# A change to a kernel

A Trainium2 kernel in Tile. Each change is traced through the code before it is run; then its result is given, and at the end why.

## The inputs

From the reference program:

~~~python
D_MODEL = 1024
BATCH = 1
SEQ = 2048
DEPTH = 1
HEAD_DIM = 64
N_HEADS_A = 8
N_KV_A = 2
N_HEADS_B = 8
N_KV_B = 2
WIDTH_A = N_HEADS_A * HEAD_DIM
WIDTH_B = N_HEADS_B * HEAD_DIM
MIX_WIDTH = WIDTH_A + WIDTH_B
Q_BLOCK = 128
WINDOW = 128
GRID_W = 64
ROPE_THETA = 10000.0
EPS = 1e-6
D_FF = ((8 * D_MODEL + 3 * 256 - 1) // (3 * 256)) * 256
IN_COLS = (N_HEADS_A + 2 * N_KV_A + N_HEADS_B + 2 * N_KV_B) * HEAD_DIM
SPLITS = tuple(int(s) for s in np.cumsum([WIDTH_A, N_KV_A * HEAD_DIM, N_KV_A * HEAD_DIM,
                                           WIDTH_B, N_KV_B * HEAD_DIM])[:])
kernel_name = "hybrid_axial_global_windowed_sink_gqa_encoder"
_drawn_inputs = setup_inputs
def setup_inputs(seed: int = 0) -> dict:
    key = jax.random.key(seed)
    ks = jax.random.split(key, 16)
    f32 = jnp.float32
    def gain(k, n):
        return 1.0 + 0.05 * jax.random.normal(k, (DEPTH, n), f32)
    def dense(k, fan_in, fan_out):
        return jax.random.normal(k, (DEPTH, fan_in, fan_out), f32) * fan_in ** -0.5
    return {
        "x": jax.random.normal(ks[0], (BATCH, SEQ, D_MODEL), f32),
        "norm_mix_pre": gain(ks[1], D_MODEL),
        "w_in": dense(ks[2], D_MODEL, IN_COLS),
        "q_norm_a": gain(ks[3], HEAD_DIM),
        "k_norm_a": gain(ks[4], HEAD_DIM),
        "sink_b": 0.5 * jax.random.normal(ks[5], (DEPTH, N_HEADS_B), f32),
        "group_norm_a": gain(ks[6], WIDTH_A),
        "group_norm_b": gain(ks[7], WIDTH_B),
        "w_out": dense(ks[8], MIX_WIDTH, D_MODEL),
        "norm_mix_post": gain(ks[9], D_MODEL),
        "norm_ffn_pre": gain(ks[10], D_MODEL),
        "w_gate": dense(ks[11], D_MODEL, D_FF),
        "w_up": dense(ks[12], D_MODEL, D_FF),
        "w_down": dense(ks[13], D_FF, D_MODEL),
        "norm_ffn_post": gain(ks[14], D_MODEL),
    }
def setup_inputs(seed=0):
    import zlib
    import numpy as np
    out = dict(_drawn_inputs(seed))
    spreads = {}
    factors = {'sink_b': 8.0}
    for name, (base, spread) in spreads.items():
        noise = np.random.default_rng([zlib.crc32(name.encode()), seed]).standard_normal(out[name].shape)
        drawn = base * np.exp(spread * noise) if base else spread * noise
        out[name] = __import__('jax').numpy.asarray(drawn.astype(out[name].dtype))
    for name, factor in factors.items():
        out[name] = (out[name] * factor).astype(out[name].dtype)
    return out
~~~

## The kernel

This version passes the check below. Parts that the changes do not touch are left out, as marked.

~~~python
from contextlib import ExitStack
import numpy as np
import concourse.bass as bass
import concourse.tile as tile
from concourse import mybir
from concourse.masks import make_identity
from concourse._compat import with_exitstack
F32 = mybir.dt.float32
F32R = mybir.dt.float32r
AF = mybir.ActivationFunctionType
ALU = mybir.AluOpType
AX = mybir.AxisListType
PSUM = bass.MemoryType.PSUM
DRAM = bass.MemoryType.DRAM
P = 128
S = 2048
D = 1024
NT = S // P
NK = D // P
HD = 64
DFF = 2816
NFF = DFF // P
CH = 512
NCH = S // CH
TPC = CH // P
EPS = 1e-6
SAFE_SCORE = 40.0
AHEAD = 3
LATE = 2
HP = 0
GAP = 400
LAG = AHEAD + LATE + 7
POOL_KT = tuple(k for k in range(NT) if k not in (7, 14, 15))
DVE_HI = ()
PREP_NS = 500
P1W = 18000
MX_NS = 200
TAILW = 18000
KV_NS = 3500
ES_ROW = 96
B0 = 432
BLAG = 2
PB = 2
GU_ORDER = (1, 6, 2, 7, 5, 4, 3)
FX_P = (1, 6)
W_BUFS = 5
WD_BUFS = 18
TAIL = 3
XR = 3
def f32(ap):
    return ap.bitcast(F32)
def r32(ap):
    return ap.bitcast(F32R)
ROWS = (slice(0, HD), slice(HD, P))
def mix(*streams):
    live = [[0.0, total, gen] for total, gen in streams]
    while live:
        s = min(live, key=lambda e: e[0] / e[1])
        try:
            s[0] += next(s[2])
        except StopIteration:
            live.remove(s)
def chain(*gens):
    for g in gens:
        yield from g
class Layer:
    def __init__(self, ctx, tc, ins, out):
# ... lines 68 to 71 left out
        dram = ctx.enter_context(tc.tile_pool(name="dram", bufs=1, space=DRAM))
        def scratch(name, shape, n):
            return [dram.tile(shape, F32, name=f"{name}{i}") for i in range(n)]
# ... lines 75 to 85 left out
        cp = ctx.enter_context(tc.tile_pool(name="const", bufs=1))
        self.sm = ctx.enter_context(tc.tile_pool(name="small", bufs=3))
        self.ident = cp.tile([P, P], F32, name="ident")
        make_identity(nc, self.ident)
        self.z1 = cp.tile([P, P], F32R, name="z1")
        nc.vector.memset(f32(self.z1)[:, 0:HD], 0.0)
        nc.vector.memset(f32(self.z1)[:, HD:P], 1.0)
        self.ones2 = cp.tile([P, 2], F32, name="ones2")
        nc.vector.memset(self.ones2, 1.0)
        self.mhalf = cp.tile([P, 16], F32, name="mhalf")
        nc.vector.memset(self.mhalf, -0.5)
        self.sink_b = cp.tile([P, 8], F32, name="sink_b")
        self.sink_c = cp.tile([8, 1], F32, name="sink_c")
        self.flag = cp.tile([1, 1], mybir.dt.int32, name="flag")
        self.gg = cp.tile([P, 8], F32, name="gg")
        self.gpre = cp.tile([P, NK], F32, name="gpre")
        self.gf = cp.tile([P, NK], F32, name="gf")
    def pool(self, name, bufs=1, side="left", psum=False):
        kw = {"space": PSUM} if psum else {}
        c = ExitStack()
        p = c.enter_context(self.tc.tile_pool(name=name, bufs=bufs, side=side, reuse_waits="tile", **kw))
        return p, c.close
    def load(self, dst, src, eng=None):
        (eng or self.nc.sync).dma_start(out=dst, in_=src)
    def bcast_row(self, dst, src):
        self.load(dst, src.partition_broadcast(P))
    def rsqrt(self, out, ssq, n, w):
        nc = self.nc
        ms = self.sm.tile([P, 16], F32, tag="ms", name="ms")
        nc.vector.tensor_scalar(ms[:, :w], ssq, 1.0 / n, EPS, op0=ALU.mult, op1=ALU.add)
        nc.gpsimd.tensor_tensor(out, ms[:, :w], self.mhalf[:, :w], op=ALU.pow)
    def bank(self, pool, tag, bufs=1):
        return pool.tile([P, 512], F32, tag=tag, bufs=bufs, name=tag)
    def mm_bank(self):
        return self.bank(self.ps, "mm", 3)
    def run(self):
        nc, tc = self.nc, self.tc
        self.ps, close_ps = self.pool("ps", psum=True)
        self.bp, close_b = self.pool("bp", 2)
        ps_p, close_pp = self.pool("ps_p", psum=True, side="right")
        self.ps_p = ps_p
        self.wp, close_wp = self.pool("wp", 2)
        self.wq, close_wq = self.pool("wq", 1, side="right")
        self.load(self.gpre, self.i["norm_mix_pre"].rearrange("(k p) -> p k", p=P))
        self.xts, self.pre, self.nat = {}, {}, {}
# ... lines 131 to 136 left out
        for g in (self.prep(0), self.prep(1)):
            for _ in g:
                pass
        mix((2 * 15552, self.proj((0, 1))), (24000, self.wait(20000, self.prep(2))))
        for t in range(2, NT):
            b = []
            last = t == NT - 1
            if t == 2:
                b += [self.heads(0), self.late_rope(1), self.heads(1)]
            else:
                if t >= 3 and not last:
                    b += [self.battn(t - 3), self.bfin(t - 3)]
                b += [self.heads(t - 1)]
            b += [self.prep(t + 1)] if t + 1 < NT else []
            if not last:
                b += [self.bmax(t - 2)]
            mix((15552, self.proj((t,))), (P1W, chain(*b)))
        close_wq()
        close_pp()
        close_kv = self.open_kv()
        self.load_kv(0)
        b = [self.battn(NT - 4), self.bfin(NT - 4), self.bmax(NT - 3), self.battn(NT - 3), self.bfin(NT - 3),
             self.heads(NT - 1)]
        for _ in chain(*b):
            pass
        close_wp()
        close_a = self.open_a(False)
        tail = chain(self.bmax(NT - 2), self.battn(NT - 2), self.bfin(NT - 2),
                     self.bmax(NT - 1), self.battn(NT - 1), self.bfin(NT - 1))
        mix((TAILW, tail), (36000, self.take(32 + LAG)), (36000, self.rest_kv()))
        close_b()
        self.rest(close_a, close_kv, close_ps)
        reg = nc.values_load(self.flag[0:1, 0:1], min_val=0, max_val=1)
        with tc.If(reg > 0):
            self.general()
    def general(self):
        self.ps, close_ps = self.pool("ps", psum=True)
        close_kv = self.open_kv()
        for q in range(NT // 4):
            self.load_kv(q)
        close_a = self.open_a(True)
        self.shifts()
        for _ in self.take(32 + LAG):
            pass
        self.rest(close_a, close_kv, close_ps)
    def open_a(self, general):
        self.shifted = general
        self.ap, close_a = self.pool("ap", 2, side="right")
        self.ps_a, self.close_pa = self.pool("ps_a", psum=True, side="right")
        self.stream = self.attn()
        self.unit = 0
        return close_a
    def rest(self, close_a, close_kv, close_ps):
        self.op, close_op = self.pool("op", 2)
        self.load_w_out()
        self.ffn_consts(self.op)
        early = {6 + (i * 8) // 8: i for i in range(8)}
        for t in range(1, NT):
            side = [self.outproj(t - 1)]
            if t in early:
                side.append(self.ffn_prep(early[t], lambda: self.op.tile([P, D], F32, tag="xr", bufs=XR, name="xr"),
                                          lambda: self.bank(self.ps_a, "ow")))
            mix((33000, self.take(32 * t + 32 + LAG)), (11300 + 9 * GAP + 8 * PREP_NS * (len(side) - 1), chain(*side)))
        for _ in self.take(1 << 30):
            pass
        close_a()
        close_kv()
        close_ps()
        self.wg = self.i["w_gate"].rearrange("(k p) n -> p k n", p=P)
        self.wu = self.i["w_up"].rearrange("(k p) n -> p k n", p=P)
        self.fx, close_fx = self.pool("fx", side="right")
        self.ps_g, close_g = self.pool("ps_g", psum=True)
        self.ngu = 0
        for _ in self.outproj(NT - 1):
            pass
        close_op()
        self.close_pa()
        self.fl, close_fl = self.pool("fl")
        self.ps_h, close_h = self.pool("ps_h", psum=True, side="right")
        self.ffn_consts(self.fl)
        NJ = NFF // 2
        for c in range(2):
            X = {}
            def sweep(c=c, X=X):
                for j in range(NJ):
                    yield from self.gate_up(c, j, X, j == 0)
            if c == 0:
                prep = chain(*(self.ffn_prep(t, self.st, self.gu_bank) for t in range(8, NT)))
                mix((NJ * 56 * 648, sweep()), (8 * 9 * PREP_NS, self.wait(3000, prep)))
            else:
                for _ in sweep():
                    pass
        close_fl()
        close_fx()
        self.fd, close_fd = self.pool("fd", side="right")
        self.gfp = self.fd.tile([P, D], F32, tag="gfp", bufs=1, name="gfp")
        self.bcast_row(self.gfp, self.i["norm_ffn_post"])
        self.down()
        close_fd()
        close_h()
        close_g()
    def wait(self, ns, gen):
        yield ns
        yield from gen
    def small_consts(self):
        nc = self.nc
        gains = self.sm.tile([1, 2, HD], F32, tag="gains", bufs=1, name="gains")
        big = self.sm.tile([1, 4], F32, tag="big", bufs=1, name="big")
# ... lines 245 to 258 left out
    def b_consts(self):
        nc, bp = self.nc, self.bp
        self.G = self.wp.tile([P, 2, 2, HD], F32, tag="G", bufs=1, name="G")
# ... lines 262 to 266 left out
        self.band = bp.tile([P, 3 * P], F32, tag="band", bufs=1, name="band")
# ... lines 268 to 272 left out
        self.VB = [bp.tile([P, 2, 2, P], F32R, tag=f"VB{r}", bufs=1, name=f"VB{r}") for r in range(self.NR)]
        self.K2B = [bp.tile([HD + 1, 2, P], F32R, tag=f"K2B{r}", bufs=1, name=f"K2B{r}") for r in range(self.NR)]
# ... lines 275 to 278 left out
        self.va = [self.wp.tile([P, 2, 192], F32R, tag=f"va{r}", bufs=1, name=f"va{r}") for r in range(1)]
        self.K2A = [self.wp.tile([HD + 1, 2, P], F32R, tag=f"K2A{r}", bufs=1, name=f"K2A{r}") for r in range(1)]
# ... lines 281 to 284 left out
    def load_w_in(self, k0, k1):
        nc, wp = self.nc, self.wp
        w_in = self.i["w_in"].rearrange("(k p) n -> p k n", p=P)
        if k0 == 0:
            self.w_hi = self.wq.tile([P, NK, 1536], F32R, tag="w_hi", bufs=1, name="w_hi")
            self.w_lo = self.wq.tile([P, NK, 1536], F32R, tag="w_lo", bufs=1, name="w_lo")
        for k in range(k0, k1):
            for n in range(3):
                raw = self.bp.tile([P, 512], F32, tag=("pf", "ph", "pl")[n], bufs=(2, PB, PB)[n], name="wraw")
                if n < 2:
# ... lines 295 to 297 left out
                    srcs = [raw[:, g * 256:(g + 1) * 256].rearrange("p (q d) -> p q d", d=HD) for g in range(2)]
                else:
                    self.load(raw.rearrange("p (a c) -> p a c", a=2),
                              w_in[:, k].rearrange("p (a c) -> p a c", a=2)[:, :, 512:768])
# ... lines 302 to 307 left out
    def load_x(self, t):
        if t < NT and t not in self.xts:
            if t == 1:
                x_t = self.wp.tile([P, 2, 640], F32, tag="nat", bufs=1, name="x_t")
                x_t = x_t.rearrange("p a b -> p (a b)")[:, 0:D]
            else:
                x_t = self.wp.tile([P, D], F32, tag="x", bufs=1, name="x_t")
            self.load(x_t, self.i["x"][t * P:(t + 1) * P, :])
            self.xts[t] = x_t
    def prep(self, t):
# ... lines 318 to 320 left out
        tab = wp.tile([P, 4, HD], F32, tag="tab", name="tab")
        self.load(tab, self.i["rope"][t * P:(t + 1) * P])
        hl = []
        for h in range(2):
            tp = self.bank(self.ps, "oo", 2) if t == 2 else self.mm_bank()
            for k in range(4):
                nc.tensor.transpose(out=tp[:, k * P:(k + 1) * P],
                                    in_=x_t[:, (h * 4 + k) * P:(h * 4 + k + 1) * P], identity=self.ident)
            xh = wp.tile([P, 4, P], F32R, tag="xh", bufs=4, name="xh")
            xl = wp.tile([P, 4, P], F32R, tag="xl", bufs=4, name="xl")
# ... lines 331 to 335 left out
        ssq = sm.tile([P, 1], F32, tag="ssq", name="ssq")
        nc.scalar.activation(x_t, x_t, AF.Square, accum_out=ssq)
        rstd = sm.tile([P, 2], F32, tag="rstd", name="rstd")
        self.rsqrt(rstd[:, 0:1], ssq, D, 1)
        nc.vector.tensor_scalar(rstd[:, 1:2], rstd[:, 0:1], 0.125, None, op0=ALU.mult)
        TA = wp.tile([P, 2, 2, HD], F32, tag="TA", bufs=2, name="TA")
# ... lines 342 to 344 left out
    def proj(self, tiles):
        nc = self.nc
        pq = {}
        for j, t in enumerate(tiles):
            pq[t] = [self.bank(self.ps_p, "pp", 3) if j == 0 else self.mm_bank() for _ in range(3)]
        for k in range(NK):
            for j, (wn, first, last) in enumerate(((0, True, False), (1, False, False), (0, False, True))):
                w = (self.w_hi, self.w_lo)[wn]
                for t in tiles:
                    lhs = self.pre[t][0][k // 4][j // 2][:, k % 4, :]
                    for n in range(3):
                        nc.tensor.matmul(pq[t][n], lhsT=lhs, rhs=w[:, k, n * 512:(n + 1) * 512],
                                         start=(k == 0 and first), stop=(k == NK - 1 and last))
                    yield 648
        for j, t in enumerate(tiles):
            self.evac(t, pq[t])
            if j == 0:
                self.rope(t)
    def evac(self, t, pq):
        nc = self.nc
        rstd = self.pre[t][1]
        nat = self.wp.tile([P, 2, 640], F32, tag="nat", bufs=1, name="nat")
        kv = pq[2].rearrange("p (a b) -> p a b", a=2)
# ... lines 368 to 378 left out
    def late_rope(self, t):
        self.rope(t)
        return
        yield
    def rope(self, t):
# ... lines 384 to 388 left out
        sq = wp.tile([P, 640], F32, tag="rs", bufs=1, name="sq")
        nc.scalar.activation(sq, a, AF.Square)
        ss = sm.tile([P, 10], F32, tag="ss", name="ss")
        nc.vector.tensor_reduce(ss, sq.rearrange("p (h d) -> p h d", d=HD), axis=AX.X, op=ALU.add)
        f = sm.tile([P, 10], F32, tag="f", name="f")
        self.rsqrt(f, ss, HD, 10)
        res = []
        for grp in (1, 0):
# ... lines 397 to 399 left out
            rc = wp.tile([P, 640], F32, tag=f"rc{grp}", bufs=1, name="rc")
            rs = wp.tile([P, 640], F32, tag="rs", bufs=1, name="rs")
            rc3 = rc.rearrange("p (h d) -> p h d", d=HD)
            rs3 = rs.rearrange("p (h d) -> p h d", d=HD)
            if grp == 0:
                parts = ((slice(0, 8), TA[:, 0, 0, :], TA[:, 0, 1, :]), (slice(8, 10), TA[:, 1, 0, :], TA[:, 1, 1, :]))
            else:
                parts = ((slice(0, 10), tab[:, 2, :], tab[:, 3, :]),)
            for hs, C, Sn in parts:
# ... lines 409 to 412 left out
                nc.vector.tensor_tensor(rs3[:, hs, 32:64], src[:, hs, 0:32],
                                        Sn[:, 32:64].unsqueeze(1).broadcast_to([P, n, 32]), op=ALU.mult)
            nc.vector.tensor_tensor(rc, rc, rs, op=ALU.add)
            res.append(rc3)
        self.roped = res[::-1]
    def heads(self, t):
        nc, wp, bp = self.nc, self.wp, self.bp
        ra, rb = self.roped
        RA = wp.tile([P, 2, 512], F32R, tag="RA", bufs=1, name="RA")
        RB = bp.tile([P, 2, 512], F32R, tag="RB", bufs=3, name="RB")
        tk = self.mm_bank()[:, 0:2 * P].rearrange("p (a c) -> p a c", a=2)
        for j, src in ((1, rb), (0, ra)):
            nc.tensor.transpose(out=tk[:, j, :], in_=src[:, 8:10, :].rearrange("p h d -> p (h d)"),
                                identity=self.ident)
        K1A = wp.tile([P, 2, P], F32R, tag="K1A", bufs=1, name="K1A")
        K2A = self.K2A[0]
        k2b = self.K2B[t % self.NR]
        dst = []
        for s in ((t - 4) // 4, t // 4, (t + 4) // 4):
            pos = t - (4 * s - 1)
            if 0 <= s < NT // 4 and 0 <= pos < 6:
                if s not in self.K1B:
                    self.K1B[s] = bp.tile([P, 2, 6 * P], F32R, tag="K1B", bufs=2, name="K1B")
                dst.append(self.K1B[s][:, :, pos * P:(pos + 1) * P])
        for g in range(2):
            for h in range(2):
                for d in dst:
                    nc.scalar.activation(d[ROWS[h], g, :], tk[ROWS[g], 1, :], AF.Copy)
                nc.scalar.activation(K1A[ROWS[h], g, :], tk[ROWS[g], 0, :], AF.Copy)
            nc.vector.tensor_tensor(k2b[0:HD, g, :], tk[ROWS[g], 1, :], f32(dst[0])[ROWS[g], g, :], op=ALU.subtract)
            nc.vector.tensor_tensor(K2A[0:HD, g, :], tk[ROWS[g], 0, :], f32(K1A)[ROWS[g], g, :], op=ALU.subtract)
        self.load(self.K1D[t // 4][t % 4], f32(K1A))
        self.load(self.K2D[t // 4][t % 4], f32(K2A))
        yield 218
        for src, R in ((rb, RB), (ra, RA)):
            tp = self.mm_bank()
            for p in range(4):
                nc.tensor.transpose(out=tp[:, p * P:(p + 1) * P],
                                    in_=src[:, 2 * p:2 * p + 2, :].rearrange("p h d -> p (h d)"), identity=self.ident)
            for g in range(2):
                nc.scalar.activation(R[ROWS[g], g, :], tp[ROWS[g]], AF.Copy)
                nc.vector.tensor_tensor(R[ROWS[1 - g], g, :], tp[ROWS[g]], f32(R)[ROWS[g], g, :], op=ALU.subtract)
            yield 436
        self.load(self.QA[t], f32(RA))
        self.RB[t] = RB
    def kwin(self, t, kb):
        pos = kb - (4 * (t // 4) - 1)
        return self.K1B[t // 4][:, :, pos * P:(pos + 1) * P]
    def bmax(self, t):
        nc, bp, sm = self.nc, self.bp, self.sm
        RB = self.RB[t]
        R2 = bp.tile([ES_ROW + 2, 2, 512], F32R, tag="R2B", bufs=1, name="R2B")
        for g in range(2):
            self.load(f32(R2)[0:HD, g, :], f32(RB)[ROWS[g], g, :])
        self.R2B[t] = R2
        lo = 1 if t == 0 else 0
        hi = 2 if t == NT - 1 else 3
        n = (hi - lo) * P
        s0 = (t % 4 + lo) * P
        seg = self.K1B[t // 4]
        mx = sm.tile([P, 8], F32, tag="mx", name="mx")
        for h in range(8):
            g, p = h // 4, h % 4
            sc = self.mm_bank()
            nc.tensor.matmul(sc[:, 0:n], lhsT=RB[:, g, p * P:(p + 1) * P], rhs=seg[:, g, s0:s0 + n],
                             start=True, stop=True)
            nc.vector.tensor_tensor_reduce(out=sc[:, 0:n], in0=sc[:, 0:n], in1=self.band[:, lo * P:hi * P],
                                           op0=ALU.add, op1=ALU.max, scale=1.0, scalar=-3.0e38,
                                           accum_out=mx[:, h:h + 1])
            yield 163
        nc.vector.tensor_tensor(mx, mx, self.sink_b, op=ALU.max)
        yield MX_NS
        tp = self.mm_bank()
        nc.tensor.transpose(out=tp[0:8, 0:P], in_=mx, identity=self.ident)
        mr = bp.tile([8, P], F32R, tag="mr", bufs=1, name="mr")
        nc.scalar.activation(mr, tp[0:8, 0:P], AF.Copy, scale=-1.0)
        es = bp.tile([8, P], F32, tag="es", bufs=1, name="es")
        nc.scalar.activation(es, f32(mr), AF.Exp, bias=self.sink_c)
        eh = bp.tile([8, 2, P], F32R, tag="eh", bufs=1, name="eh")
        nc.scalar.activation(eh[:, 0, :], es, AF.Copy)
        nc.vector.tensor_tensor(eh[:, 1, :], es, f32(eh)[:, 0, :], op=ALU.subtract)
        self.load(f32(R2)[HD:HD + 1].rearrange("o g (p c) -> o (g p) c", p=4), f32(mr))
        for j in range(2):
            self.load(f32(R2)[ES_ROW + j:ES_ROW + j + 1].rearrange("o g (p c) -> o (g p) c", p=4), f32(eh)[:, j, :])
        yield 109
    def battn(self, t):
        nc, bp = self.nc, self.bp
        RB, R2 = self.RB.pop(t), self.R2B.pop(t)
        kbs = [kb for kb in (t - 1, t, t + 1) if 0 <= kb < NT]
        units = [(g, kb) for g in range(2) for kb in kbs]
        oT = bp.tile([P, 512], F32, tag="oT", bufs=1, name="oT")
        den = bp.tile([P, 512], F32, tag="den", bufs=1, name="den")
        pend, O = {}, {}
        for u in range(len(units) + BLAG):
            if u < len(units):
                g, kb = units[u]
                sc = self.mm_bank()
                nc.tensor.matmul(sc, lhsT=self.kwin(t, kb)[:, g, :], rhs=RB[:, g, :], start=True, stop=False)
                nc.tensor.matmul(sc, lhsT=self.K2B[kb % self.NR][:, g, :], rhs=R2[0:HD + 1, g, :], start=False, stop=True)
                pf = bp.tile([P, 512], F32, tag="pf", bufs=2, name="pf")
                nc.scalar.activation(pf, sc, AF.Exp)
                if kb != t:
                    sg = 1 if kb > t else -1
                    pv = pf.rearrange("p (h c) -> p h c", h=4)
                    nc.gpsimd.affine_select(out=pv, in_=pv, pattern=[[0, 4], [sg, P]], compare_op=ALU.is_ge,
                                            fill=0.0, base=0, channel_multiplier=-sg)
                ph = bp.tile([P, 512], F32R, tag="ph", bufs=PB, name="ph")
                pl = bp.tile([P, 512], F32R, tag="pl", bufs=PB, name="pl")
                nc.scalar.activation(ph, pf, AF.Copy)
                nc.vector.tensor_tensor(pl, pf, f32(ph), op=ALU.subtract)
                pend[u] = ph, pl
                yield 432 if u >= BLAG else B0
            if u >= BLAG:
                g, kb = units[u - BLAG]
                ph, pl = pend.pop(u - BLAG)
                f, l = kb == kbs[0], kb == kbs[-1]
                if f:
                    O[g] = self.bank(self.ps, "oo", 2)
                V = self.VB[kb % self.NR]
                nc.tensor.matmul(O[g], lhsT=V[:, g, 0, :], rhs=ph, start=f, stop=False)
                nc.tensor.matmul(O[g], lhsT=V[:, g, 1, :], rhs=ph, start=False, stop=False)
                nc.tensor.matmul(O[g], lhsT=V[:, g, 0, :], rhs=pl, start=False, stop=False)
                if l:
                    nc.tensor.matmul(O[g], lhsT=self.z1[ES_ROW:ES_ROW + 2, :], rhs=R2[ES_ROW:ES_ROW + 2, g, :],
                                     start=False, stop=True)
                    nc.scalar.activation(den[ROWS[g]], O[g][HD:P], AF.Copy)
                    nc.scalar.activation(oT[ROWS[g]], O[g][0:HD], AF.Copy)
                yield 648
        self.bend = oT, den
    def bfin(self, t):
        oT, den = self.bend
        for j in range(4):
            self.normalize(oT, den, j)
            yield 200
        self.load(self.OB[t], oT)
    def open_kv(self):
        self.kv, close_kv = self.pool("kv", 2, side="right")
        ap = self.kv
        self.K1 = ap.tile([P, NT, 2, P], F32R, tag="K1", bufs=1, name="K1")
        self.K2 = ap.tile([HD + 1, NT, 2, P], F32R, tag="K2", bufs=1, name="K2")
        self.V = ap.tile([P, NT, 2, 192], F32R, tag="V", bufs=1, name="V")
        self.qt, self.fin = {}, {}
        self.nxy, self.ns = 0, 0
        self.load_q(0)
        return close_kv
    def load_kv(self, q):
        ts = slice(4 * q, 4 * q + 4)
        self.load(f32(self.K1)[:, ts], self.K1D[q].rearrange("t p g c -> p t g c"))
        self.load(f32(self.K2)[:, ts], self.K2D[q].rearrange("t p g c -> p t g c"))
        self.load(f32(self.V)[:, ts], self.VD[q].rearrange("t p g c -> p t g c"))
    def rest_kv(self):
        for q in range(1, NT // 4):
            self.load_kv(q)
            yield KV_NS
    def shifts(self):
        nc, ap, sm = self.nc, self.ap, self.sm
        for t in range(NT):
            RA = [ap.tile([P, 512], F32R, tag="pha", bufs=6, name="RAs") for g in range(2)]
            for g in range(2):
                self.load(f32(RA[g]), self.QA[t][:, g, :])
            mx = sm.tile([P, 8, 4], F32, tag="mx4", name="mx4")
            for h in range(8):
                g, p = h // 4, h % 4
                for q in range(4):
                    sc = self.mm_bank()
                    nc.tensor.matmul(sc.rearrange("p (t c) -> p t c", t=4), lhsT=RA[g][:, p * P:(p + 1) * P],
                                     rhs=self.K1[:, 4 * q:4 * q + 4, g, :], start=True, stop=True)
                    nc.vector.tensor_reduce(mx[:, h, q:q + 1], sc, axis=AX.X, op=ALU.max)
            m1 = sm.tile([P, 8], F32, tag="mx", name="m1")
            nc.vector.tensor_reduce(m1, mx, axis=AX.X, op=ALU.max)
            tp = self.mm_bank()
            nc.tensor.transpose(out=tp[0:8, 0:P], in_=m1, identity=self.ident)
            mr = sm.tile([8, P], F32R, tag="mrs", bufs=1, name="mrs")
            nc.scalar.activation(mr, tp[0:8, 0:P], AF.Copy, scale=-1.0)
            self.load(self.SH[t], f32(mr))
        self.load_shift(0)
    def load_q(self, t):
        if t >= NT or t in self.qt:
            return
        R1 = self.kv.tile([P, 2, 512], F32R, tag="R1", name="R1")
        R2 = self.kv.tile([HD + 1, 2, 512], F32R, tag="R2", name="R2")
        self.load(f32(R1), self.QA[t])
        for g in range(2):
            self.load(f32(R2)[0:HD, g, :], self.QA[t][ROWS[g], g, :])
        self.qt[t] = R1, R2
        if t > 0 and self.shifted:
            self.load_shift(t)
    def load_shift(self, t):
        self.load(f32(self.qt[t][1])[HD:HD + 1].rearrange("o g (p c) -> o (g p) c", p=4),
                  self.SH[t].rearrange("(o h) c -> o h c", o=1))
    def s_bank(self, t):
        if t == 0:
            return self.mm_bank()
        self.ns += 1
        return self.bank(self.ps_a, "a1") if self.ns % 4 == 0 else self.mm_bank()
    def xy_banks(self, t):
        if t == 0:
            return [self.bank(self.ps_a, "a1"), self.bank(self.ps_a, "a2")]
        r = []
        for _ in range(2):
            r.append(self.bank(self.ps_a, "a2") if self.nxy % 3 == 2 else self.bank(self.ps, "oo", 2))
            self.nxy += 1
        return r
    def take(self, stop):
        while self.unit < stop:
            try:
                with self.tc.high_priority(offset=HP):
                    c = next(self.stream)
            except StopIteration:
                return
            yield c
    def normalize(self, o, den, j):
        cs = slice(j * P, (j + 1) * P)
        self.nc.vector.reciprocal(den[:, cs], den[:, cs])
        self.nc.vector.tensor_tensor(o[:, cs], o[:, cs], den[:, cs], op=ALU.mult)
    def attn(self):
        nc, ap = self.nc, self.ap
        units = [(t, g, kt) for t in range(NT) for g in range(2) for kt in range(NT)]
        pend, acc, XY, out, later, norm = {}, {}, {}, {}, {}, {}
        for u in range(len(units) + AHEAD + LATE + 6):
            self.unit = u
            if u < len(units):
                t, g, kt = units[u]
                if g == 0 and kt == 8:
                    self.qt.pop(t - 1, None)
                    self.load_q(t + 1)
                R1, R2 = self.qt[t]
                sc = self.s_bank(t)
                nc.tensor.matmul(sc, lhsT=self.K1[:, kt, g, :], rhs=R1[:, g, :], start=True, stop=False)
                n = HD + 1 if self.shifted else HD
                nc.tensor.matmul(sc, lhsT=self.K2[0:n, kt, g, :], rhs=R2[0:n, g, :], start=False, stop=True)
                nc.scalar.activation(sc, sc, AF.Exp)
                ph = ap.tile([P, 512], F32R, tag="pha", bufs=6, name="pha")
                pl = ap.tile([P, 512], F32R, tag="pla", bufs=4, name="pla")
                if kt in DVE_HI:
                    nc.vector.tensor_copy(ph, sc)
                else:
                    nc.scalar.activation(ph, sc, AF.Copy)
                nc.vector.tensor_tensor(pl, sc, f32(ph), op=ALU.subtract)
                if kt in POOL_KT:
                    a = acc.get((t, g))
                    if a is None:
                        acc[t, g] = ph
                    elif a.dtype == F32R:
                        acc[t, g] = ap.tile([P, 512], F32, tag="acc", name="acc")
                        nc.gpsimd.tensor_tensor(acc[t, g], f32(a), f32(ph), op=ALU.add)
                    else:
                        nc.gpsimd.tensor_tensor(a, a, f32(ph), op=ALU.add)
                pend[u] = ph, pl
                yield 432
            if 0 <= u - AHEAD < len(units):
                t, g, kt = units[u - AHEAD]
                ph, pl = pend.pop(u - AHEAD)
                f, l = kt == 0, kt == NT - 1
                if f:
                    XY[t, g] = self.xy_banks(t)
                X, Y = XY[t, g]
                nc.tensor.matmul(X, lhsT=self.V[:, kt, g, 0:P], rhs=ph, start=f, stop=l)
                nc.tensor.matmul(Y, lhsT=self.V[:, kt, g, HD:192], rhs=pl, start=f, stop=False)
                if kt not in POOL_KT:
                    nc.tensor.matmul(Y, lhsT=self.z1, rhs=ph, start=False, stop=False)
                if l:
                    if g == 0:
                        out[t] = (ap.tile([P, 512], F32, tag="oa", bufs=2, name="oa"),
                                  ap.tile([P, 512], F32, tag="dena", bufs=1, name="dena"))
                    oa = out[t][0]
                    nc.scalar.activation(oa[ROWS[g]], X[HD:P], AF.Copy)
                    nc.vector.tensor_tensor(oa[ROWS[g]], X[0:HD], oa[ROWS[g]], op=ALU.add)
                    later[u + LATE] = t, g
                yield 432
            if u in later:
                t, g = later.pop(u)
                oa, den = out[t]
                X, Y = XY.pop((t, g))
                a = acc.pop((t, g))
                ah = ap.tile([P, 512], F32R, tag="aha", bufs=1, name="aha")
                al = ap.tile([P, 512], F32R, tag="ala", bufs=1, name="ala")
                nc.scalar.activation(ah, a, AF.Copy)
                nc.vector.tensor_tensor(al, a, f32(ah), op=ALU.subtract)
                nc.tensor.matmul(Y, lhsT=self.z1, rhs=ah, start=False, stop=False)
                nc.tensor.matmul(Y, lhsT=self.z1, rhs=al, start=False, stop=True)
                nc.scalar.activation(den[ROWS[g]], Y[HD:P], AF.Copy)
                nc.vector.tensor_tensor(oa[ROWS[g]], Y[0:HD], oa[ROWS[g]], op=ALU.add)
                if g == 1:
                    norm[u + 1] = t, oa, den, 0
                yield 432
            if u in norm:
                t, oa, den, j = norm.pop(u)
                self.normalize(oa, den, j)
                if j < 3:
                    norm[u + 1] = t, oa, den, j + 1
                else:
                    self.fin[t] = oa
    def load_w_out(self):
        nc, op = self.nc, self.op
        self.wo_hi = op.tile([P, 8, D], F32R, tag="wo_hi", bufs=1, name="wo_hi")
        self.wo_lo = op.tile([P, 8, D], F32R, tag="wo_lo", bufs=1, name="wo_lo")
        for j in range(8):
            raw = op.tile([P, D], F32, tag="xr", bufs=XR, name="woraw")
            for h in range(2):
                r0 = 512 * (j // 4) + 256 * h + HD * (j % 4)
                self.load(raw[ROWS[h]], self.i["w_out"][r0:r0 + HD])
            nc.scalar.activation(self.wo_hi[:, j], raw, AF.Copy, scale=self.gg[:, j:j + 1])
            nc.vector.scalar_tensor_tensor(self.wo_lo[:, j], raw, self.gg[:, j:j + 1], f32(self.wo_hi[:, j]),
                                           op0=ALU.mult, op1=ALU.subtract)
    def outproj(self, t):
        nc, op, sm = self.nc, self.op, self.sm
        ob = op.tile([P, 512], F32, tag="ob", bufs=1, name="ob")
        self.load(ob, self.OB[t])
        gs = self.bank(self.ps_a, "ow")
        hl = []
        for j, o in ((1, ob), (0, self.fin.pop(t))):
            h_ = op.tile([P, 512], F32R, tag="oh", name="oh")
            l_ = op.tile([P, 512], F32R, tag="ol", name="ol")
# ... lines 727 to 730 left out
            sq = op.tile([P, 512], F32, tag="sqo", bufs=1, name="sqo")
            nc.scalar.activation(sq, o, AF.Square)
            yield GAP
            rd = op.tile([P, P], F32, tag="rd", bufs=1, name="rd")
            nc.vector.tensor_reduce(rd, sq.rearrange("p (h c) -> p c h", h=4), axis=AX.X, op=ALU.add)
            nc.tensor.matmul(gs[:, 2 * j:2 * j + 2], lhsT=rd, rhs=self.ones2, start=True, stop=True)
            hl.append((h_, l_))
            yield 430
        hl = hl[::-1]
        rg = sm.tile([P, 4], F32, tag="rg", name="rg")
        self.rsqrt(rg, gs[:, 0:4], 512, 4)
        mix_ = op.tile([P, D], F32, tag="mix", bufs=1, name="mix")
        for n in range(2):
            cs = slice(n * 512, (n + 1) * 512)
            for j in range(2):
                h_, l_ = hl[j]
                ps = self.bank(self.ps_a, "ow")
                for p in range(4):
                    pc = slice(p * P, (p + 1) * P)
                    k = 4 * j + p
                    nc.tensor.matmul(ps, lhsT=h_[:, pc], rhs=self.wo_hi[:, k, cs], start=(p == 0), stop=False)
                    yield 216
                    nc.tensor.matmul(ps, lhsT=h_[:, pc], rhs=self.wo_lo[:, k, cs], start=False, stop=False)
                    yield 216
                    nc.tensor.matmul(ps, lhsT=l_[:, pc], rhs=self.wo_hi[:, k, cs], start=False, stop=(p == 3))
                    yield 216
                if j == 0:
                    nc.scalar.activation(mix_[:, cs], ps, AF.Copy, scale=rg[:, 0:1])
                else:
                    nc.vector.scalar_tensor_tensor(mix_[:, cs], ps, rg[:, 2:3], mix_[:, cs],
                                                   op0=ALU.mult, op1=ALU.add)
                yield GAP
        self.load(self.MX[t], mix_)
    def ffn_consts(self, pool):
        self.gpost = pool.tile([P, D], F32, tag="gpost", bufs=1, name="gpost")
        self.bcast_row(self.gpost, self.i["norm_mix_post"])
    def ffn_prep(self, t, tile, bank):
# ... lines 768 to 774 left out
        s2 = sm.tile([P, 2], F32, tag="s2", name="s2")
        r2 = sm.tile([P, 2], F32, tag="r2", name="r2")
# ... lines 777 to 780 left out
        yield PREP_NS
        nc.vector.tensor_tensor(x_t, x_t, m_t, op=ALU.add)
        self.load(self.X2[t], x_t)
        yield PREP_NS
# ... lines 785 to 790 left out
        for s in range(2):
            tp = bank()
            for k in range(4):
                nc.tensor.transpose(out=tp[:, k * P:(k + 1) * P],
# ... lines 795 to 798 left out
        if not late:
            self.load(self.XA[c][q], xv)
            return
        self.load(self.XB[c][q][:, 0], xv[:, 1])
        xo = tile()
        ov = xo.rearrange("p (s k c) -> p s k c", s=2, k=4)
        self.load(ov, self.XA[c][q])
        T = nc.gpsimd.tensor_tensor
# ... lines 807 to 814 left out
    X_SRC = {1: (0, 0), 2: (0, 1), 3: (1, 0), 7: (1, 1), 6: (1, 2), 5: (1, 3), 4: (1, 4)}
    def x_combo(self, c, p):
        nc = self.nc
        pool = self.fx if p in FX_P else self.fl
        xh = pool.tile([P, 4, CH], F32R, tag=f"xh{p}", bufs=1, name=f"xh{p}")
        xl = pool.tile([P, 4, CH], F32R, tag=f"xl{p}", bufs=1, name=f"xl{p}")
        b, s = self.X_SRC[p]
        for h in range(2):
# ... lines 823 to 828 left out
            for q in range(2):
                nc.scalar.activation(hi[:, q], st[:, q], AF.Copy)
                nc.vector.tensor_tensor(lo[:, q], st[:, q], f32(hi[:, q]), op=ALU.subtract)
        return xh, xl
    def st(self):
        return self.fl.tile([P, D], F32, tag="st", bufs=4, name="st")
    def w_load(self, w, j):
        nc, fx = self.nc, self.fx
        raw = fx.tile([P, NK, 2 * P], F32, tag="wraw", bufs=2, name="wraw")
        self.load(raw, w[:, :, 2 * P * j:2 * P * (j + 1)])
        A = {(r, s): raw[:, 4 * s:4 * s + 4, r * P:(r + 1) * P] for r in (0, 1) for s in (0, 1)}
        S = {i: fx.tile([P, 4, P], F32, tag=f"s{i}", bufs=1, name=f"s{i}") for i in range(1, 5)}
        self.sums(nc.gpsimd, S, A[0, 0], A[0, 1], A[1, 0], A[1, 1])
        return {1: A[0, 0], 2: A[0, 1], 3: S[4], 4: A[1, 1], 5: S[1], 6: S[2], 7: S[3]}
    def sums(self, eng, S, a11, a12, a21, a22):
        eng.tensor_tensor(S[1], a21, a22, op=ALU.add)
        eng.tensor_tensor(S[2], S[1], a11, op=ALU.subtract)
        eng.tensor_tensor(S[3], a11, a21, op=ALU.subtract)
        eng.tensor_tensor(S[4], a12, S[2], op=ALU.subtract)
    def gate_up(self, c, j, X, fresh):
        nc, fx = self.nc, self.fx
        gate = {}
        for u, w in enumerate((self.wg, self.wu)):
            ops = self.w_load(w, j)
            o = {}
            def sb(name, bufs):
                return fx.tile([P, CH], F32, tag=f"{name}{u}", bufs=bufs, name=name)
            def done(key, src):
                if u == 0:
                    nc.scalar.activation(o[key], src, AF.Silu)
                    gate[key] = o[key]
                else:
                    eng = nc.vector if key in ("11", "12") else nc.gpsimd
                    eng.tensor_tensor(gate[key], gate[key], src, op=ALU.mult)
            for p in GU_ORDER:
# ... lines 864 to 866 left out
                wh = fx.tile([P, 4, P], F32R, tag="wh", bufs=W_BUFS, name="wh")
                wl = fx.tile([P, 4, P], F32R, tag="wl", bufs=W_BUFS, name="wl")
# ... lines 869 to 899 left out
        S = dict(zip((1, 2, 3, 4), (o["11"], o["12"], o["21"], o["22"])))
# ... lines 901 to 903 left out
    def gu_bank(self):
        self.ngu += 1
        return self.bank(self.ps_g, "gu", 5) if self.ngu % 8 < 5 else self.bank(self.ps_h, "gv", 3)
    NJ = NFF // 2
    B_SRC = {1: (0, 0), 2: (1, 0), 3: (1, 1)}
    def wd_quarter(self, j, r, n):
        st = self.fd.tile([P, CH], F32, tag="wdr", bufs=4, name="wdr")
        f = 2 * j + r
        self.load(st, self.i["w_down"][f * P:(f + 1) * P, n * CH:(n + 1) * CH])
        return st
    def wd_combo(self, p, j):
# ... lines 915 to 917 left out
        elif p == 5:
            src = self.T[j] = fd.tile([P, CH], F32, tag=f"T{j}", bufs=1, name=f"T{j}")
# ... lines 920 to 929 left out
        wh = fd.tile([P, CH], F32R, tag="wdh", bufs=WD_BUFS, name="wdh")
        wl = fd.tile([P, CH], F32R, tag="wdl", bufs=WD_BUFS, name="wdl")
# ... lines 932 to 934 left out
    def a_combo(self, p, c, j):
        nc, fd = self.nc, self.fd
        st = fd.tile([P, CH], F32, tag="ar", bufs=3, name="ar")
        self.load(st, self.AC[c][j][:, p - 1])
        ah = fd.tile([P, CH], F32R, tag="ah", bufs=4, name="ah")
        al = fd.tile([P, CH], F32R, tag="al", bufs=4, name="al")
        nc.scalar.activation(ah, st, AF.Copy)
        nc.vector.tensor_tensor(al, st, f32(ah), op=ALU.subtract)
        return ah, al
    def down_product(self, p, c, W, last=False):
        nc = self.nc
        acc = [self.gu_bank() for _ in range(4)]
# ... lines 947 to 962 left out
    def down(self):
        nc, fd = self.nc, self.fd
        self.T, W = {}, {}
        C = [[fd.tile([P, 4, CH], F32, tag=f"C{c}{i}", bufs=1, name=f"C{c}{i}") for i in range(4)] for c in range(2)]
        V = nc.vector.tensor_tensor
        for p in (1, 5, 6, 7, 4):
# ... lines 969 to 985 left out
            W = {}
# ... lines 987 to 993 left out
        W = {}
# ... lines 995 to 1000 left out
    def finish(self, t, y0, y1):
        nc, fd, sm = self.nc, self.fd, self.sm
        x_t = fd.tile([P, D], F32, tag="x2", bufs=2, name="x2f")
        self.load(x_t, self.X2[t])
        sq = sm.tile([P, 2], F32, tag="fsq", name="fsq")
        s1 = sm.tile([P, 1], F32, tag="fs1", name="fs1")
        r = sm.tile([P, 1], F32, tag="fr", name="fr")
        for n, y in enumerate((y0, y1)):
            junk = fd.tile([P, CH], F32, tag="junk", bufs=1, name="junkf")
# ... lines 1010 to 1018 left out
def encoder_layer(ctx: ExitStack, tc: tile.TileContext, ins, out):
    Layer(ctx, tc, ins, out).run()
_INS = ["x", "norm_mix_pre", "w_in", "q_norm_a", "k_norm_a", "sink_b", "group_norm_a", "group_norm_b", "w_out",
        "norm_mix_post", "norm_ffn_pre", "w_gate", "w_up", "w_down", "norm_ffn_post"]
def rope_tables():
    rows = S // 64
    row = np.repeat(np.arange(rows, dtype=np.float32), 64)
    col = np.tile(np.arange(64, dtype=np.float32), rows)
# ... lines 1027 to 1036 left out
def kernel(**inputs):
# ... lines 1038 to 1045 left out
    for name in _INS + ["rope"]:
        a = arrays[f"in_{name}_dram"]
        args[name] = nc.dram_tensor(f"in_{name}_dram", a.shape, mybir.dt.from_np(a.dtype), kind="ExternalInput").ap()
    out = nc.dram_tensor("out_0_dram", (S, D), F32, kind="ExternalOutput").ap()
# ... lines 1050 to 1054 left out
~~~

## The check

Each version is built for the chip and then run in the instruction-level simulator with its race detector on. The run must end, and the outputs must be finite and agree with the reference within bounds. A version can fail by a data race, a semaphore race, a deadlock, NaN or inf, wrong values, a read of memory that it has not written, or a refusal by the build. The simulator fills memory that was never written with NaN and refuses most reads of bytes that still belong to an earlier tile. Tile gives a tile its slot at its first write; tiles of one tag take their slots in the order in which the code first writes them, while other ready work may be reordered; a deadlock over slots is found when the kernel is built.

## Change 1, to the kernel above

~~~diff
--- before.py
+++ after.py
@@ -36,6 +36,8 @@
 P1W = 18000
 MX_NS = 200
 TAILW = 18000
+EARLY = 12
+EARLY_NS = 3000
 KV_NS = 3500
 ES_ROW = 96
 B0 = 432
@@ -153,17 +155,18 @@
             mix((15552, self.proj((t,))), (P1W, chain(*b)))
         close_wq()
         close_pp()
-        close_kv = self.open_kv()
+        close_kv = self.open_kv(False)
         self.load_kv(0)
-        b = [self.battn(NT - 4), self.bfin(NT - 4), self.bmax(NT - 3), self.battn(NT - 3), self.bfin(NT - 3),
-             self.heads(NT - 1)]
-        for _ in chain(*b):
-            pass
+        b = chain(self.battn(NT - 4), self.bfin(NT - 4), self.bmax(NT - 3), self.battn(NT - 3),
+                  self.heads(NT - 1), self.bfin(NT - 3))
+        kv = self.rest_kv()
+        mix((24000, b), (24000, self.wait(EARLY_NS, self.take(EARLY))), (24000, kv))
+        self.load_kv(NT // 4 - 1)
         close_wp()
-        close_a = self.open_a(False)
+        self.ap, close_a = self.pool("ap", 2, side="right")
         tail = chain(self.bmax(NT - 2), self.battn(NT - 2), self.bfin(NT - 2),
                      self.bmax(NT - 1), self.battn(NT - 1), self.bfin(NT - 1))
-        mix((TAILW, tail), (36000, self.take(32 + LAG)), (36000, self.rest_kv()))
+        mix((TAILW, tail), (36000, self.take(32 + LAG)))
         close_b()
         self.rest(close_a, close_kv, close_ps)
         reg = nc.values_load(self.flag[0:1, 0:1], min_val=0, max_val=1)
@@ -171,21 +174,14 @@
             self.general()
     def general(self):
         self.ps, close_ps = self.pool("ps", psum=True)
-        close_kv = self.open_kv()
+        close_kv = self.open_kv(True)
         for q in range(NT // 4):
             self.load_kv(q)
-        close_a = self.open_a(True)
+        self.ap, close_a = self.pool("ap", 2, side="right")
         self.shifts()
         for _ in self.take(32 + LAG):
             pass
         self.rest(close_a, close_kv, close_ps)
-    def open_a(self, general):
-        self.shifted = general
-        self.ap, close_a = self.pool("ap", 2, side="right")
-        self.ps_a, self.close_pa = self.pool("ps_a", psum=True, side="right")
-        self.stream = self.attn()
-        self.unit = 0
-        return close_a
     def rest(self, close_a, close_kv, close_ps):
         self.op, close_op = self.pool("op", 2)
         self.load_w_out()
@@ -545,7 +541,11 @@
             self.normalize(oT, den, j)
             yield 200
         self.load(self.OB[t], oT)
-    def open_kv(self):
+    def open_kv(self, general):
+        self.shifted = general
+        self.ps_a, self.close_pa = self.pool("ps_a", psum=True, side="right")
+        self.stream = self.attn()
+        self.unit = 0
         self.kv, close_kv = self.pool("kv", 2, side="right")
         ap = self.kv
         self.K1 = ap.tile([P, NT, 2, P], F32R, tag="K1", bufs=1, name="K1")
@@ -561,13 +561,13 @@
         self.load(f32(self.K2)[:, ts], self.K2D[q].rearrange("t p g c -> p t g c"))
         self.load(f32(self.V)[:, ts], self.VD[q].rearrange("t p g c -> p t g c"))
     def rest_kv(self):
-        for q in range(1, NT // 4):
+        for q in range(1, NT // 4 - 1):
             self.load_kv(q)
             yield KV_NS
     def shifts(self):
         nc, ap, sm = self.nc, self.ap, self.sm
         for t in range(NT):
-            RA = [ap.tile([P, 512], F32R, tag="pha", bufs=6, name="RAs") for g in range(2)]
+            RA = [self.kv.tile([P, 512], F32R, tag="pha", bufs=6, name="RAs") for g in range(2)]
             for g in range(2):
                 self.load(f32(RA[g]), self.QA[t][:, g, :])
             mx = sm.tile([P, 8, 4], F32, tag="mx4", name="mx4")
@@ -601,9 +601,9 @@
         self.load(f32(self.qt[t][1])[HD:HD + 1].rearrange("o g (p c) -> o (g p) c", p=4),
                   self.SH[t].rearrange("(o h) c -> o h c", o=1))
     def s_bank(self, t):
+        self.ns += 1
         if t == 0:
-            return self.mm_bank()
-        self.ns += 1
+            return self.bank(self.ps_a, "ow") if self.ns % 2 == 0 else self.mm_bank()
         return self.bank(self.ps_a, "a1") if self.ns % 4 == 0 else self.mm_bank()
     def xy_banks(self, t):
         if t == 0:
@@ -626,7 +626,7 @@
         self.nc.vector.reciprocal(den[:, cs], den[:, cs])
         self.nc.vector.tensor_tensor(o[:, cs], o[:, cs], den[:, cs], op=ALU.mult)
     def attn(self):
-        nc, ap = self.nc, self.ap
+        nc = self.nc
         units = [(t, g, kt) for t in range(NT) for g in range(2) for kt in range(NT)]
         pend, acc, XY, out, later, norm = {}, {}, {}, {}, {}, {}
         for u in range(len(units) + AHEAD + LATE + 6):
@@ -642,8 +642,8 @@
                 n = HD + 1 if self.shifted else HD
                 nc.tensor.matmul(sc, lhsT=self.K2[0:n, kt, g, :], rhs=R2[0:n, g, :], start=False, stop=True)
                 nc.scalar.activation(sc, sc, AF.Exp)
-                ph = ap.tile([P, 512], F32R, tag="pha", bufs=6, name="pha")
-                pl = ap.tile([P, 512], F32R, tag="pla", bufs=4, name="pla")
+                ph = self.kv.tile([P, 512], F32R, tag="pha", bufs=6, name="pha")
+                pl = self.kv.tile([P, 512], F32R, tag="pla", bufs=4, name="pla")
                 if kt in DVE_HI:
                     nc.vector.tensor_copy(ph, sc)
                 else:
@@ -654,7 +654,7 @@
                     if a is None:
                         acc[t, g] = ph
                     elif a.dtype == F32R:
-                        acc[t, g] = ap.tile([P, 512], F32, tag="acc", name="acc")
+                        acc[t, g] = self.kv.tile([P, 512], F32, tag="acc", name="acc")
                         nc.gpsimd.tensor_tensor(acc[t, g], f32(a), f32(ph), op=ALU.add)
                     else:
                         nc.gpsimd.tensor_tensor(a, a, f32(ph), op=ALU.add)
@@ -673,8 +673,8 @@
                     nc.tensor.matmul(Y, lhsT=self.z1, rhs=ph, start=False, stop=False)
                 if l:
                     if g == 0:
-                        out[t] = (ap.tile([P, 512], F32, tag="oa", bufs=2, name="oa"),
-                                  ap.tile([P, 512], F32, tag="dena", bufs=1, name="dena"))
+                        out[t] = (self.ap.tile([P, 512], F32, tag="oa", bufs=2, name="oa"),
+                                  self.ap.tile([P, 512], F32, tag="dena", bufs=1, name="dena"))
                     oa = out[t][0]
                     nc.scalar.activation(oa[ROWS[g]], X[HD:P], AF.Copy)
                     nc.vector.tensor_tensor(oa[ROWS[g]], X[0:HD], oa[ROWS[g]], op=ALU.add)
@@ -685,8 +685,8 @@
                 oa, den = out[t]
                 X, Y = XY.pop((t, g))
                 a = acc.pop((t, g))
-                ah = ap.tile([P, 512], F32R, tag="aha", bufs=1, name="aha")
-                al = ap.tile([P, 512], F32R, tag="ala", bufs=1, name="ala")
+                ah = self.ap.tile([P, 512], F32R, tag="aha", bufs=1, name="aha")
+                al = self.ap.tile([P, 512], F32R, tag="ala", bufs=1, name="ala")
                 nc.scalar.activation(ah, a, AF.Copy)
                 nc.vector.tensor_tensor(al, a, f32(ah), op=ALU.subtract)
                 nc.tensor.matmul(Y, lhsT=self.z1, rhs=ah, start=False, stop=False)
~~~

### Trace

1. The hunks, in order.
 - Constants `EARLY = 12` and `EARLY_NS = 3000` are added.
 - `run`: `open_kv(False)`. The b chain now ends `heads(NT - 1), bfin(NT - 3)` and is mixed with `take(EARLY)` and `rest_kv()`. `self.load_kv(NT // 4 - 1)` follows the mix. `ap` opens after `close_wp()`, and `rest_kv` leaves the tail mix.
 - `general`: `open_kv(True)`, with `ap` opened inline. `open_a` is removed.
 - `open_kv` takes over `shifted`, `ps_a` (PSUM tags a1, a2, ow), `stream` and `unit`.
 - `rest_kv`: `range(1, NT // 4 - 1)`, so quarters 1 and 2.
 - `shifts`: tag pha moves to `kv`.
 - `s_bank`: `ns` also counts for t == 0, which now alternates between ow and mm.
 - `attn`: pha (6), pla (4) and acc (2) move to `kv`. oa, dena, aha and ala use `self.ap`.

2. Space. Does `kv` fit beside `wp` and `bp`? K1 is 16·2·128·4 = 16384 bytes per partition and K2 is 16384. V is 16·2·192·4 = 24576. R1 and R2, two slots each, are 8192 + 8192. pha is 12288, pla 8192 and acc 4096. The sum is 98304. The printed `wq` tiles, w_hi and w_lo, take 2·8·1536·4 = 98304, and they stood on the same side beside the same `wp` and `bp`. `close_wq()` precedes `open_kv(False)`, so the new `kv` needs exactly what those two tiles had. Later, `kv` + `ap` is 98304 + oa 4096 + dena 2048 + aha 2048 + ala 2048 = 108544. Before it was 73728 + 34816 = 108544, so that total is unchanged.

3. PSUM. `ps` holds mm 3 + oo 2 = 5 banks. `ps_a` holds a1, a2 and ow = 3, which makes 8. `close_pp()` gives back the three pp banks before `ps_a` opens. `general` has the same 5 + 3.

4. Names. `attn` is a generator, so `self.ap` is looked up only when reached. Its first use is oa at `l` with kt 15, i.e. u = 15 + 3 = 18. In `run`, is `self.ap` set by then? `take(12)` stops well before 18 and `self.ap` is assigned before `take(32 + LAG)`. `self.kv` is set in `open_kv`, and `self.nxy, self.ns = 0, 0` precede any `s_bank` call.

5. The b chain. `bfin(13)` now follows `heads(15)`. `self.bend` from `battn(13)` stays until then, since no other `battn` comes between, and oT and den keep their single slots. `heads(15)` needs an RB slot out of 3. RB 13 was popped by `battn(13)` before it, and 14 and 15 are the ones in use. K1D[3] gets its last tile, position 3, from `heads(15)`, and `load_kv(3)` is issued after the whole mix. That is right for the load itself.

6. Which quarters are loaded before the early attention? `load_kv(0)` is issued before the mix. In the mix all ratios start at 0. b runs first, then wait yields 3000 (0.125), then rest_kv issues quarter 1 and yields 3500 (0.146). b catches up to 0.125. The attention starts at 0.125, and rest_kv issues quarter 2 once it is the minimum at 0.146, after one or two attention steps of 432/24000 = 0.018. kt 4 comes at u = 4 and kt 8 at u = 8, both later. So kt 0..11 have their loads issued before their reads in program order, and the dependency tracking orders them.

7. How far does `take(12)` go? The loop is `while self.unit < stop: ... c = next(self.stream)`. `self.unit = u` is set inside the generator at the top of a unit. The first call sets unit 0, issues the scores of kt 0 and yields. Units 0, 1 and 2 yield once each. From u = 3 on there are two yields, one after the scores and one after the V products (u - 3).
 - Middle trip u = 8: `self.load_q(1)` reads QA[1], stored by `heads(1)` long before. It takes the second R1/R2 slot. Then come the scores of kt 8.
 - u = 11: scores of kt 11, yield; V products of kt 8, yield. `self.unit` is still 11.
 - The test is 11 < 12, so `next` is called again. `if u in later` and `if u in norm` are false (the first `later` key is 20). The loop enters u = 12, sets `self.unit = 12`, and runs the first part of unit 12 up to its yield. Only then does 12 < 12 fail.

 So thirteen score units are issued, with kt = 0..12, not twelve.

8. What does unit 12 read? `units[12]` is (t 0, g 0, kt 12). The code issues `nc.tensor.matmul(sc, lhsT=self.K1[:, kt, g, :], ...)` and then `lhsT=self.K2[0:n, kt, g, :]` with kt = 12. Who writes K1[:, 12] and K2[:, 12]? Only `load_kv(3)`, by `ts = slice(12, 16)`. `rest_kv` is now `range(1, 3)`, giving 1 and 2. `self.load_kv(NT // 4 - 1)` stands after `mix(...)`, and `mix` returns only once every stream is exhausted, `take(EARLY)` included.

 Could the mix order rescue it? No, because no stream in the mix issues quarter 3. Could scheduling rescue it? No, because the read precedes the write in traced order. The load is therefore a write after that read and is made to wait for it. The read finds no writer inside K1 for those bytes.

9. What is in those bytes? K1 lies in the region that `wq` released. The byte range for kt 12 of K1, within a tile written so far only in kt 0..11, still belongs to w_hi or w_lo, or was never written. Either way the read is of data that this tile never received. V is not touched for kt 12 in this mix, since the V products reached are kt 8.

10. Remaining places, briefly.
 - `s_bank` at t = 0: ow is a one-slot tag. The next ow user in time is `outproj(0)`, in `rest`, after `take(44)`, and t = 0 score banks end at u = 31. No cycle is seen.
 - a1 and a2 for (0, g 1) at u = 19, against the old Y closed at u = 20, are unchanged. The matmuls that close Y do not depend on the new bank, so they can be scheduled first.
 - pha: unit 12 takes the seventh pha tile onward in rotation. Old ones are released by V products at lag 3 and by the GpSimd adds. The first ph serves as `a` only until the kt 1 add.
 - `general` loads all four quarters before `take`, so the same overshoot does no harm there.
 - GpSimd gets only SBUF operands in the moved code.
 - Parts of `run`, `prep` and `evac` are left out; none of the steps above rests on them, apart from VD being stored in a hidden part, which step 8 does not need.

11. Weighing. Space, banks and names close. The finding of steps 7 to 9 holds on every schedule: the scores of kt 12 are issued before quarter 3 is loaded. It is met in the early mix, ahead of any output comparison. The forecast is a refused read of K1 bytes that hold another tile's data or nothing. If stale data were let through, wrong scores or NaN would follow, but the read itself comes first.

Verdict before the run: it reads memory that it has not written, or goes out of bounds (chance of passing: 4 in 100).

### Result

The version read memory that it had not written, or went out of bounds.

~~~text
RuntimeError: Attempt to read data for sbuf tensor K1_4910 (id: 710) accessed memory that's potentially conflicting with
  - w_hi_231 (line 285, id: 18)
~~~

## Trying a fix

Steps 7 to 9 found it: `take(EARLY)` with 12 also issues unit 12, which reads kt 12 of K1_4910 (id 710), unwritten bytes still held by w_hi_231 (line 285, id 18). The early stop must end at unit 11; `heads(NT - 1)` keeps quarter 3 late.

~~~diff
--- before.py
+++ after.py
@@ -37,5 +37,5 @@
 MX_NS = 200
 TAILW = 18000
-EARLY = 12
+EARLY = 11
 EARLY_NS = 3000
 KV_NS = 3500
~~~

With 11, the V-product yield of unit 10 leads to one more call, which issues the scores of unit 11 and stops. Thus only kt 0 to 11 are read, all from quarters 0 to 2, which the mix issues before kt 4. Unit 12 follows `load_kv(3)` in the tail. Space and banks do not change; 98304 bytes and eight banks still hold. The remaining risk is a slot cycle or race in the early mix that the refused read hid. Chance of passing: 88 in 100.

The patched version passed the check.

The run confirms the stop value, and nothing more shows in the check; the patched version was not run on a chip. This cures the fault. It takes two steps out of the early part, the V products of kt 8 in unit 11 and the unintended scores of unit 12; twelve score units still overlap the b chain. The overshoot stays in `take`, the other place to mend. The try's forecast says of quarters 0 to 2 "which the mix issues before kt 4", but `self.load_kv(0)` stands before the mix, which issues only quarters 1 and 2.

## Why change 1 failed

The deciding rule is the checker's refusal of bytes still owned by an earlier tile; the stop arithmetic comes from the code.

In the passing kernel `rest_kv` had reached quarter 3 by 7000 of 36000, while unit 12 came after 21 attention yields, 9072 of 36000. Pacing protected it.

A chip would be harmed too (not run): the traced order puts the read before the load, so kt 12 scores would use leftover weight bytes.

The trace in hindsight. The forecast before the first run was right. Steps 7 and 8 decided it, and both hold.

Step 10 is false at "unit 12 takes the seventh pha tile onward": one pha tile is made per unit, so unit 6 takes the seventh and unit 12 the thirteenth. The finding does not rest on it.

Step 9 left open whether the bytes were unwritten or another tile's; the message settles that they may still belong to the input weights. The patched version passed with the space, the banks and the reordered b chain of the change untouched, in line with steps 2, 3 and 5. No deciding step rested on left-out lines.

To carry over. When a generator is cut short by a counter that it updates itself, count the units it really enters (here one more than the stop value), and check that every load those units need is issued before the unit that reads it.
